# A change to a kernel

A Trainium2 kernel in raw Bass. Each change is traced through the code before it is run; then its result is given, and at the end why.

## The inputs

From the reference program:

~~~python
D_MODEL = 1024
BATCH = 1
SEQ = 512
DEPTH = 2
N_SUB = 3
HALF_STEP = 0.5
D_FF = 2816
CONV_WIDTH = 4
EPS = 1e-6
LRU_WIDTH = D_MODEL
LRU_HEADS = 8
LRU_BLOCK = LRU_WIDTH // LRU_HEADS
LRU_C = 8.0
SSD_WIDTH = D_MODEL
SSD_HEADDIM = 64
SSD_HEADS = SSD_WIDTH // SSD_HEADDIM
SSD_GROUPS = 2
SSD_STATE = 128
SSD_CHUNK = 128
SSD_CONV_DIM = SSD_WIDTH + 2 * SSD_GROUPS * SSD_STATE
HYB_SPLITS = (LRU_WIDTH, 2 * LRU_WIDTH, 2 * LRU_WIDTH + SSD_WIDTH, 2 * LRU_WIDTH + SSD_WIDTH + SSD_CONV_DIM)
HYB_IN = HYB_SPLITS[-1] + SSD_HEADS
HYB_OUT = LRU_WIDTH + SSD_WIDTH
MLSTM_WIDTH = 2 * D_MODEL
MLSTM_HEADS = 4
MLSTM_HEADDIM = MLSTM_WIDTH // MLSTM_HEADS
MLSTM_QKV_BLOCK = 4
MLSTM_CHUNK = 64
N_EVEN = (DEPTH + 1) // 2
N_ODD = DEPTH // 2
DEPTH_2 = 1
HEAD_DIM = 64
ATTN_GROUPS = ((128, 1), (512, 4), (2048, 16))
ATTN_HEADS_PER_GROUP = 4
ATTN_HEADS = ATTN_HEADS_PER_GROUP * len(ATTN_GROUPS)
ATTN_WIDTH = ATTN_HEADS * HEAD_DIM
ATTN_BLOCK = 128
ROPE_THETA = 500000.0
def setup_inputs(seed=0):
    out = dict(first_inputs(seed))
    for name, value in second_inputs(seed + 1).items():
        if name != "x":
            out[name + "_2"] = value
    return out
def setup_inputs(seed=0):
    import zlib
    import numpy as np
    out = dict(_drawn_inputs(seed))
    spreads = {}
    factors = {'lru_ba': 8.0,
     'lru_bx': 8.0,
     'ssd_conv_b': 2.992,
     'ssd_d': 3.202,
     'mlstm_conv_b': 3.139,
     'mlstm_norm_g': 2.741,
     'mlstm_skip': 4.074,
     'norm_mix_post_2': 3.839,
     'norm_ffn_pre_2': 3.513,
     'norm_ffn_post_2': 4.148,
     'iclr_a0_2': 5.989,
     'gn_w_2': 4.386,
     'gn_b_2': 8.0}
    for name, (base, spread) in spreads.items():
        noise = np.random.default_rng([zlib.crc32(name.encode()), seed]).standard_normal(out[name].shape)
        drawn = base * np.exp(spread * noise) if base else spread * noise
        out[name] = __import__('jax').numpy.asarray(drawn.astype(out[name].dtype))
    for name, factor in factors.items():
        out[name] = (out[name] * factor).astype(out[name].dtype)
    return out
~~~

## The kernel

This version passes the check below. Parts that the changes do not touch are left out, as marked.

~~~python
from contextlib import ExitStack, contextmanager, nullcontext
import numpy as np
import concourse.bass as bass
from concourse import mybir
F32 = mybir.dt.float32
F32R = mybir.dt.float32r
I32 = mybir.dt.int32
ALU = mybir.AluOpType
ACT = mybir.ActivationFunctionType
AX_X = mybir.AxisListType.X
P = 128
S = 512
NT = S // P
D = 1024
DC = D // P
FF = 2816
FC = FF // P
RING = 4
SPLIT = 2
KB_MAX = FC // 2
SLOT_BYTES = KB_MAX * P * 4
EPS = 1e-6
# ... lines 23 to 29 stand in the diff
HYB = DC + XBC + 2 * DC
CONV = 4
ML_H = 4
MLC = 2 * D // P
HC = MLC // ML_H
HEADS, HD = 12, 64
# ... lines 36 to 53 left out
    at, out = 0, {}
# ... lines 55 to 59 left out
    def __init__(self, sem):
        self.sem, self.base = sem, 0
# ... lines 62 to 64 left out
    def __init__(self, eng, count, start=0):
        self.eng, self.count, self.n, self.start = eng, count, 0, start
# ... lines 67 to 75 left out
    K.stage_sems = []
# ... lines 77 to 81 left out
    K.stage_sems = None
def open_block(K):
    K.block_scope = K.nc.Block()
    K.block = K.block_scope.__enter__()
def close_block(K):
    K.block_scope.__exit__(None, None, None)
    K.block = None
    if K.retired:
        retire(K, K.retired)
        K.retired = []
# ... lines 92 to 95 left out
def setup(nc, ctx, dram):
    K = Core()
    K.nc, K.dram, K.ctx = nc, dram, ctx
    K.top = [nc.sbuf_base]
    def at(name, shape, dtype, offset):
        return nc.alloc_sbuf_tensor_at(name, shape, dtype, offset=offset)
    def sb(name, shape, dtype=F32):
        n = int(np.prod(shape[1:])) * 4
        K.top[0] = (K.top[0] + 31) // 32 * 32
        t = at(name, shape, dtype, K.top[0])
        K.top[0] += n
        return t
    K.at, K.sb = at, sb
    K.stage_sems, K.block, K.retired = None, None, []
    def sem(name):
        if K.stage_sems is None:
            return ctx.enter_context(nc.semaphore(name))
        K.stage_sems.append(nc.alloc_semaphore(name=name))
        return K.stage_sems[-1]
    K.sem = sem
    K.count = lambda name: Count(K.sem(name))
    K.cols_at, ncols = column_map()
    K.x = sb("residual", [P, DC, S])
    K.h_at = (K.top[0] + 31) // 32 * 32
    K.h_hi = sb("h_hi", [P, DC, S], F32R)
    K.h_lo_at = (K.top[0] + 31) // 32 * 32
    K.h_lo = sb("h_lo", [P, DC, S], F32R)
    K.w_raw_at = (K.top[0] + 31) // 32 * 32
    K.w_raw = sb("w_raw", [P, RING, KB_MAX * P])
    K.w_hi_at = (K.top[0] + 31) // 32 * 32
    K.w_hi = sb("w_hi", [P, SPLIT, KB_MAX * P], F32R)
    K.w_lo_at = (K.top[0] + 31) // 32 * 32
    K.w_lo = sb("w_lo", [P, SPLIT, KB_MAX * P], F32R)
    K.cols = sb("cols", [P, ncols])
    K.consts = sb("consts", [P, NCONST])
    K.mods = sb("mods", [P, 192])
# ... lines 132 to 137 stand in the diff
    K.causal = K.consts[:, 2 * P:3 * P]
    K.ps = [nc.alloc_psum_tensor(f"bank{i}", [P, S], F32) for i in range(8)]
    K.w_loaded = [K.sem(f"w_loaded{i}") for i in range(RING)]
    K.hi_done = K.count("w_hi_done")
    K.lo_done = K.count("w_lo_done")
    K.tile_mm = K.count("tile_mm")
    K.bank_free = K.count("bank_free")
    K.ada_loaded, K.ada_base = [K.sem(f"ada_loaded{i}") for i in range(2)], 0
    K.ada_step, K.ada_mm, K.ada_out = K.count("ada_step"), K.count("ada_mm"), K.count("ada_out")
    K.sq_done, K.sq_added = K.count("sq_done"), K.count("sq_added")
# ... lines 148 to 155 stand in the diff
CONSTANTS = ["ident", "ones", "causal"]
NCONST = len(CONSTANTS) * P
def col(K, name, i=0, n=1):
    a, _ = K.cols_at[name]
    return K.cols[:, a + i:a + i + n]
# ... lines 161 to 164 left out
def split_hi(K, act, kb, slot, half, g):
    act.wait_ge(K.w_loaded[slot], 16 * (g // RING + 1) if isinstance(g, int) else (g + (RING - slot)) * (16 // RING))
    act.wait_ge(K.tile_mm.sem, g + PRIMED - 1)
    K.nc.scalar.activation(K.w_hi[:, half, 0:kb * P], K.w_raw[:, slot, 0:kb * P], ACT.Copy).then_inc(K.hi_done.sem, 1)
def split_lo(K, dve, kb, slot, half, g):
    dve.wait_ge(K.hi_done.sem, g + PRIMED + 1)
    K.nc.vector.tensor_tensor(K.w_lo[:, half, 0:kb * P], K.w_raw[:, slot, 0:kb * P],
                              K.w_hi[:, half, 0:kb * P].bitcast(F32), ALU.subtract).then_inc(K.lo_done.sem, 1)
PRIMED = 4
def rolled(eng, n, body, apart=None):
    first = 1 if apart and n > 1 else 0
# ... lines 176 to 179 left out
            body(i, False)
# ... lines 181 to 187 stand in the diff
    assert n_tiles % turn == 0 and g0 % RING == 0 and turn % RING == 0
    done0 = g0 + PRIMED
    with one_block(K) as block:
        @block.sync
        def _(sp):
# ... lines 193 to 196 left out
            for j in range(fetched, RING):
# ... lines 198 to 203 stand in the diff
                    ahead = turn * i + j + RING
# ... lines 205 to 214 left out
        def _(act):
            if head:
                head.act(act, lambda: split_hi(K, act, kb, 1 % RING, 1 % SPLIT, g0 + 1))
# ... lines 218 to 225 stand in the diff
                        split_hi(K, act, nxt[1], 0, 0, g0 + t + 1)
# ... lines 227 to 231 left out
        @block.vector
# ... lines 233 to 243 stand in the diff
                        split_lo(K, dve, nxt[1], 0, 0, g0 + t + 1)
# ... lines 245 to 250 left out
        def _(pe):
# ... lines 252 to 293 left out
            if aside:
                aside.pe_last(pe)
# ... lines 296 to 301 stand in the diff
            def _(pool):
# ... lines 303 to 316 left out
        c.base = K.tile0 + PRIMED
# ... lines 318 to 325 stand in the diff
        sp.dma_start(self.tiles[:, self.SLOT[tile], :],
                     self.K.dram["ada"][bass.ds(ADA_TILES * group + tile, 1)].rearrange("o p n -> p (o n)")).then_inc(self.K.ada_loaded[self.SLOT[tile]], 16)
# ... lines 328 to 337 left out
    def accumulate(self, dve, i, j):
        K, v = self.K, self.K.nc.vector
        for tile in self.STEP[j]:
            slot = self.SLOT[tile]
            dve.wait_ge(K.ada_loaded[slot], 32 * i + (K.ada_base + tile // 2 + 1) * 16)
# ... lines 343 to 349 stand in the diff
                    dve.wait_ge(K.ada_step.sem, K.ada_step(8 * i + n))
                    ins = v.scalar_tensor_tensor(self.acc[:], block, c, self.acc[:], ALU.mult, ALU.add)
                ins.then_inc(K.ada_step.sem, 1)
# ... lines 353 to 357 left out
    def reduce(self, pe, i):
        K = self.K
# ... lines 360 to 363 left out
        last.then_inc(K.ada_mm.sem, 1)
# ... lines 365 to 370 stand in the diff
def first_block(K, first):
# ... lines 372 to 394 stand in the diff
            for j in range(RING):
# ... lines 396 to 414 left out
        def _(dve):
# ... lines 416 to 419 left out
            v.memset(tiny[:, 3:4], 0.0).then_inc(K.ada_out.sem, 1)
# ... lines 421 to 439 stand in the diff
        @block.tensor
# ... lines 441 to 449 left out
        c.base = PRIMED
    K.ada_out.base = 1
    squares.advance()
# ... lines 453 to 492 stand in the diff
            last = mm(K.ps[self.ROW][:, t * P:(t + 1) * P], K.rs[:, t:t + 1].to_broadcast([P, P]), K.ident, start=True, stop=True)
        last.then_inc(K.rms_row.sem, 1)
    def rms_act(self, act):
        K = self.K
        act.wait_ge(K.rms_sum.sem, K.rms_sum(1))
        K.nc.scalar.activation(K.rs[:], K.ps[self.SUM][:, 0:NT], ACT.Sqrt, bias=col(K, "eps"), scale=1.0 / D).then_inc(K.rms_root.sem, 1)
    def rms_dve(self, dve):
        K, v = self.K, self.K.nc.vector
        dve.wait_ge(K.rms_root.sem, K.rms_root(1))
        v.reciprocal(K.rs[:], K.rs[:]).then_inc(K.rms_step.sem, 1)
    def rms_advance(self):
        K = self.K
# ... lines 505 to 519 stand in the diff
    def dve(self, dve, second_weights):
        K, v = self.K, self.K.nc.vector
        dve.wait_ge(K.bank_free.sem, K.bank_free(0))
# ... lines 523 to 532 stand in the diff
        for c in range(DC):
            dve.wait_ge(K.h_hi_done.sem, K.h_hi_done(c + 1))
            v.scalar_tensor_tensor(K.h_lo[:, c, :], K.t[:, c, :], self.shift[:, c:c + 1], K.h_hi[:, c, :].bitcast(F32),
# ... lines 536 to 545 stand in the diff
    with one_block(K) as block:
# ... lines 547 to 563 left out
        if store:
            @block.sync
            def _(sp):
                for c in range(DC):
                    sp.wait_ge(K.x_written.sem, K.x_written(c + 2))
                    sp.dma_start(K.dram["out"][:, c, :], K.x[:, c, :]).then_inc(store, 16)
                sp.wait_ge(store, 16 * DC)
# ... lines 571 to 606 stand in the diff
    def pe_wait(pe, i, j, t):
        if j % 2 == 0:
            pe.wait_ge(done.sem, done(2 * i + j // 2 - 1))
    def act_evac(act, i, j, t, mm_done):
# ... lines 611 to 618 left out
    def dve_evac(dve, i, j, t, mm_done):
# ... lines 620 to 627 left out
    gemm(K, w_gu, DC, 2 * FC, (w_down, KB_MAX), mm, pe_wait, act_evac, dve_evac, side=side, head=head)
    low = K.gu_lo_done(0)
    for c in (done, sil_done, guhi_done, K.gu_lo_done):
        c.base += FC
# ... lines 632 to 643 stand in the diff
    def pe_wait(pe, i, j, t):
        if j % tpo == 0:
            pe.wait_ge(free.sem, free(banks * i + j // tpo - banks + 1))
        if ready:
            ready(pe, j)
    def dve_evac(dve, i, j, t, mm_done):
# ... lines 650 to 656 stand in the diff
            o = banks * i + j // tpo
            if isinstance(o, int) and o == DC - 1:
# ... lines 659 to 666 stand in the diff
    wa, ba = K.cols_at[weights][0], K.cols_at[bias][0]
    def act_evac(act, i, j, t, mm_done):
# ... lines 669 to 675 left out
    def dve_evac(dve, i, j, t, mm_done):
# ... lines 677 to 679 left out
        for tap in range(CONV):
            at = lead - CONV + 1 + tap
            src = raw[:, bass.ds(j % 2 if ring else o, 1), at:at + S]
            w = K.cols[:, bass.ds(wa + tap * n_all + o0 + o, 1)]
            if tap == 0:
                ins = nc.vector.tensor_scalar(y, src, w, K.cols[:, bass.ds(ba + o0 + o, 1)], ALU.mult, ALU.add)
# ... lines 686 to 690 left out
def stream_out(K, w, n, nxt, act_evac, dve_evac=None, post=None, head=None, squares=None, fetched=RING, fetch=RING, aside=None, slots_free=None, ready=None, bank0=0):
    free = K.bank_free
    def mm(k, j):
        return K.h_hi[:, k, :], K.h_lo[:, k, :], bank0 + j, k == 0, k == DC - 1
    def pe_wait(pe, i, j, t):
        pe.wait_ge(free.sem, free(t - RING + 1))
        if ready:
            ready(pe, j)
    gemm(K, w, DC, n, nxt, mm, pe_wait, act_evac, dve_evac, post=post, head=head, squares=squares,
         fetched=fetched, fetch=fetch, aside=aside, slots_free=slots_free)
    free.base += n
# ... lines 702 to 727 left out
def hybrid(K, nxt, head):
    nc, d = K.nc, K.dram
    A = K.arena
    proj = K.at("proj", [P, HYB, S], F32, A)
    B = A + HYB * S * 4
# ... lines 733 to 742 left out
    XB, GATE, Z = DC, DC + XBC, DC + XBC + DC
# ... lines 744 to 766 left out
    ae, de = conv_evacs(K, raw, proj, 0, 0, "hyb_conv_w", "hyb_conv_b", DC + XBC)
    stream_out(K, d["w_hyb"][0:DC], DC, (d["w_hyb"][XB:GATE], DC), ae, de, post=dt_product, head=head)
    K.conv_step.base += CONV * DC
    ae, de = conv_evacs(K, raw, proj, XB, XB, "hyb_conv_w", "hyb_conv_b", DC + XBC)
# ... lines 771 to 778 left out
def lru(K, proj, XB, GATE, wax, wax_loaded, dt_raw, dt_mm):
    nc, d = K.nc, K.dram
    B = K.arena + HYB * S * 4
# ... lines 782 to 887 left out
def ssd(K, proj, XB, Z, B, dt):
# ... lines 889 to 891 left out
    def sb(name, shape, where=0):
        t = K.at("ssd_" + name, shape, F32, off[where])
        off[where] += (int(np.prod(shape[1:])) * 4 + 31) // 32 * 32
        return t
# ... lines 896 to 965 left out
    BC, XT, ST, Y = (0, 1), 2, 2, 3
    ps = [[K.ps[4 * g + n] for n in range(4)] for g in range(SSD_G)]
    STATES = 1 + 2 * (NT - 2)
    groups = range(SSD_G)
    with nc.Block() as block:
# ... lines 971 to 1021 left out
        def _(dve):
# ... lines 1023 to 1029 left out
            def pairs(i, last):
# ... lines 1031 to 1054 left out
                for g in groups:
                    dve.wait_ge(N["y_mm"][g], i + 1)
                    y = xdt[g][:].rearrange("p c w -> p (c w)")
                    v.scalar_tensor_tensor(y, xs[g][:], K.cols[:, bass.ds(dcol + g * SSD_PAIRS + i, 1)], ps[g][Y][:], ALU.mult, ALU.add).then_inc(N["z"][g], 1)
                    dve.wait_ge(N["z"][g], i + 1)
                    zc = proj[:, bass.ds(Z + g * SSD_PAIRS + i, 1), :]
# ... lines 1061 to 1067 stand in the diff
    lo = K.at("hyb_lo", [P, n, S], F32R, K.arena)
    B = K.arena + HYB * S * 4
    sq = K.at("hyb_sq", [P, DC, S], F32, B)
    rstd = K.at("hyb_rstd", [P, SSD_G, S], F32, B + DC * S * 4)
    sq_done, sum_done, r_done, root_done, v_done, hi_done = (K.sem(f"hyb_{k}") for k in ("sq", "sum", "r", "root", "v", "hi"))
    per = DC // SSD_G
    ng = K.cols_at["ssd_norm_g"][0]
    lo_done = [K.sem(f"hyb_lo{n}") for n in range(2)]
    with one_block(K) as block:
# ... lines 1077 to 1103 left out
        def _(dve):
# ... lines 1105 to 1110 left out
            for g in range(SSD_G):
                dve.wait_ge(root_done, g + 1)
                with dve.Fori(per * g, per * (g + 1)) as c:
                    y = proj[:, bass.ds(GATE + DC + c, 1), :]
                    v.scalar_tensor_tensor(y, y, K.cols[:, bass.ds(ng + c, 1)], rstd[:, g:g + 1, :], ALU.mult, ALU.mult).then_inc(v_done, 1)
            with dve.Fori(DC, 2 * DC) as c:
                dve.wait_ge(hi_done, c + 1)
                low(v, c).then_inc(lo_done[1], 1)
# ... lines 1119 to 1131 stand in the diff
    xm = M.xm = K.at("ml_xm", [P, MLC, ML_PAD], F32, A)
# ... lines 1133 to 1135 left out
    B = XC + (1 + MLC) * S * 4
    at = [B]
    def sb(name, shape):
        t = K.at("ml_" + name, shape, F32, at[0])
        at[0] += (int(np.prod(shape[1:])) * 4 + 31) // 32 * 32
        return t
# ... lines 1142 to 1144 left out
    M.through = sb("through", [P, MLC, 2, ML_F])
# ... lines 1146 to 1149 left out
    at[0] = rows
# ... lines 1151 to 1160 left out
    conv_act, de = conv_evacs(K, xm, xc1, 1, 0, "ml_conv_w", "ml_conv_b", MLC, ring=False, lead=ML_LEAD)
# ... lines 1162 to 1175 left out
    free = K.bank_free
    def act_evac(act, i, j, t, mm_done):
# ... lines 1178 to 1181 left out
    def dve_evac(dve, i, j, t, mm_done):
# ... lines 1183 to 1187 left out
    def ready(pe, j):
        if j == 3:
            pe.wait_ge(spread_read, ML_H)
    stream_out(K, d["w_z"], MLC, (d["w_mdown"], DC), act_evac, dve_evac, fetched=ML_FETCH, bank0=4, ready=ready,
               slots_free=lambda sp: sp.wait_ge(written, MLC))
# ... lines 1193 to 1199 stand in the diff
        self.K, self.M, self.silu = K, M, silu
        self.qk_loaded, self.gates_loaded = K.sem("ml_qk_loaded"), K.sem("ml_gates_loaded")
        M.rest_loaded = K.sem("ml_rest_loaded")
        self.fold_mm, self.summed = K.sem("ml_fold_mm"), K.count("ml_gate_weights_summed")
    def loads(self, sp):
        d, M = self.K.dram, self.M
        sp.dma_start(M.blocks[:], d["w_blocks"]).then_inc(self.gates_loaded, 16)
        sp.dma_start(M.wg[:].rearrange("p n k -> p (n k)"), d["w_gates"]).then_inc(self.gates_loaded, 16)
    def loads_last(self, sp):
        d, M = self.K.dram, self.M
        sp.dma_start(M.wqk[:], d["w_qk_t"]).then_inc(self.qk_loaded, 16)
        sp.dma_start(M.wv[:], d["w_v"]).then_inc(M.rest_loaded, 16)
        sp.dma_start(M.gates[:, 0:4 * ML_H], d["ml_gates"]).then_inc(M.rest_loaded, 16)
    def pool(self, pool):
        gp, M = self.K.nc.gpsimd, self.M
        link = Chain(pool, self.summed)
        link(gp.memset(M.through[:], 0.0))
        pool.wait_ge(self.gates_loaded, 32)
        n = 3 * MLC * ML_B
        link(gp.tensor_tensor(M.wg[:], M.wg[:], M.blocks[:, :, None].to_broadcast([P, n, 2 * ML_H]), ALU.mult))
        part = M.wg[:].rearrange("p (n o) k -> p n o k", o=ML_B)
        for o in range(1, ML_B):
            link(gp.tensor_tensor(part[:, :, 0, :], part[:, :, 0, :], part[:, :, o, :], ALU.add))
        link(gp.tensor_tensor(M.through[:, :, 0, 0:2 * ML_H], part[:, 0:MLC, 0, :], part[:, MLC:2 * MLC, 0, :], ALU.add))
        link(gp.tensor_copy(M.through[:, :, 1, 0:2 * ML_H], part[:, 2 * MLC:3 * MLC, 0, :]))
        M.through_ready = (self.summed.sem, link.n)
    def pe_last(self, pe):
        K, M = self.K, self.M
        pe.wait_ge(self.qk_loaded, 16)
        for c in range(MLC):
            last = K.nc.tensor.matmul(K.ps[4 + c // HC][:, c % HC * P:(c % HC + 1) * P], M.wqk[:, c, 1, :], M.wqk[:, c, 0, :], start=True, stop=True)
        last.then_inc(self.fold_mm, 1)
    def act_last(self, act):
        K, M = self.K, self.M
        act.wait_ge(self.fold_mm, 1)
        for n in range(ML_H):
            K.nc.scalar.activation(M.fold[:, n * HC:(n + 1) * HC, :], K.ps[4 + n][:].rearrange("p (c k) -> p c k", c=HC), ACT.Copy)
        self.silu(act, MLC)
ML_SOFTPLUS = 12 + LOG1P_TERMS
def ml_heads(K, M):
    nc, mm = K.nc, K.nc.tensor.matmul
# ... lines 1241 to 1246 left out
    sq = K.at("mlh_sq", [P, HC, S], F32, raw)
# ... lines 1248 to 1251 left out
    which, bias = M.gates[:, 0:2 * ML_H], M.gates[:, 2 * ML_H:]
# ... lines 1253 to 1255 left out
    mean, dn, rec, rr, var, sc = (M.small[:, n, 0:NT] for n in range(8, 14))
# ... lines 1257 to 1268 left out
    def e_of(sb, at=0, n=None):
# ... lines 1270 to 1517 left out
                sig(w.tensor_tensor(sc, sc, rec, ALU.mult), "scale")
# ... lines 1519 to 1550 left out
def second_block(K):
    nc, d = K.nc, K.dram
    A = K.arena
# ... lines 1554 to 1558 left out
    raw2 = K.at("shift_raw2", [P, 2, S + 1], F32, A + 8192 + 4096 + 3 * DC * S * 4)
# ... lines 1560 to 1566 stand in the diff
        pad = K.sem(f"shift_pad{n}")
        with one_block(K) as block:
            @block.vector
# ... lines 1570 to 1579 stand in the diff
            close_block(K)
# ... lines 1581 to 1601 left out
    free, merged, hi_done, lo_done = K.bank_free, K.count("merged"), K.sem("merged_hi"), K.sem("merged_lo")
    def mm(k, j):
        if k < 2:
            return o_hi[:, k, :], o_lo[:, k, :], 2 * j, k == 0, k == 1
        return r_hi[:, k - 2, :], r_lo[:, k - 2, :], 2 * j + 1, k == 2, k == 1 + DC
# ... lines 1607 to 1612 left out
    def dve_evac(dve, i, j, t, mm_done):
# ... lines 1614 to 1625 left out
    squares = Squares(K, "mix", A + 8192 + 4096, RING)
    def square_mix(dve, i, j, t, mm_done):
        dve.wait_ge(free.sem, free(t + 1))
        squares.by_dve(dve, mix[:, bass.ds(t, 1), :], t, j % 2)
# ... lines 1630 to 1636 stand in the diff
    f = K.at("ffn_out", [P, DC, S], F32, A + 2 * HF * S * 4)
# ... lines 1638 to 1640 left out
    for half in range(2):
        def act_evac(act, i, j, t, mm_done):
# ... lines 1643 to 1646 left out
        def dve_evac(dve, i, j, t, mm_done):
# ... lines 1648 to 1655 left out
        def mm(k, j):
            kc = (j % 2) * DC + k
            return u_hi[:, kc, :], u_lo[:, kc, :], j // 2, kc == 0, kc == HF - 1
# ... lines 1659 to 1671 left out
        squares = Squares(K, "ffn", K.h_at) if half else None
# ... lines 1673 to 1685 left out
    nc, free = K.nc, K.bank_free
# ... lines 1687 to 1702 left out
    at = [base]
    def sb(name, shape, dt=F32):
        t = K.at("at_" + name, shape, dt, at[0])
        at[0] += (int(np.prod(shape[1:])) * 4 + 31) // 32 * 32
        return t
# ... lines 1708 to 1863 left out
        per = 3 if wide == 2 else 1
# ... lines 1865 to 1924 left out
    at = [base]
    def sb(name, shape):
        t = K.at("rw_" + name, shape, F32, at[0])
        at[0] += (int(np.prod(shape[1:])) * 4 + 31) // 32 * 32
        return t
# ... lines 1930 to 1948 left out
    rn, rs = sb("rn", [P, NC]), sb("rs", [P, NC])
# ... lines 1950 to 2556 left out
def mod(K, layer, sub, which):
    a = layer * 72 + sub * 24 + which * 8
    return K.mods[:, a:a + 8]
def build(nc, dram, plan=None):
    with ExitStack() as ctx:
        K = setup(nc, ctx, dram)
        K.prod_done = K.count("prod_done")
        K.conv_step = K.count("conv_step")
# ... lines 2565 to 2570 left out
        K.stored = K.sem("out_stored")
        open_block(K)
# ... lines 2573 to 2601 stand in the diff
def chunks(v):
# ... lines 2603 to 2605 left out
def layout(I):
    I = {k: np.asarray(v) for k, v in I.items()}
# ... lines 2608 to 2624 left out
    row, column = np.arange(P)[:, None], np.arange(P)[None, :]
    masks = {"ident": row == column, "ones": np.ones((P, P)), "causal": row <= column}
    out["consts"] = np.concatenate([masks[n] for n in CONSTANTS], axis=1).astype(np.float32)
    ada = [I["ada_w"][0], I["ada_w"][1], I["ada_w_2"][0]]
# ... lines 2629 to 2635 left out
    gate, x_lru, z, xbc = w_in[:, :D], w_in[:, D:2 * D], w_in[:, 2 * D:3 * D], w_in[:, 3 * D:3 * D + XBC * P]
# ... lines 2637 to 2639 left out
    out["w_hout"] = tiles_of(I["hyb_w_out"][0], DC)
    up = I["mlstm_w_up"][0]
    out["w_xm"], out["w_z"] = tiles_of(up[:, :2 * D], DC), tiles_of(up[:, 2 * D:], DC)
    out["w_mdown"] = tiles_of(I["mlstm_w_down"][0], DC)
# ... lines 2644 to 2654 left out
    which = (np.arange(P)[:, None] % ML_F == np.arange(2 * ML_H)[None, :]).astype(np.float32)
# ... lines 2656 to 2672 left out
    own, sub = column <= row, (column <= row) & (column // 32 == row // 32)
# ... lines 2674 to 2698 left out
    arrays, dram = {}, {}
# ... lines 2700 to 2702 left out
        dram[name] = nc.dram_tensor(f"in_{name}", a.shape, _mybir.dt.from_np(a.dtype), kind="ExternalInput").ap()
# ... lines 2704 to 2707 left out
~~~

## The check

Each version is built for the chip and then run in the instruction-level simulator with its race detector on. The run must end, and the outputs must be finite and agree with the reference within bounds. A version can fail by a data race, a semaphore race, a deadlock, NaN or inf, wrong values, a read of memory that it has not written, or a refusal by the build. The simulator fills memory that was never written with NaN and refuses most reads of bytes that still belong to an earlier tile.

## Change 1, to the kernel above

~~~diff
--- before.py
+++ after.py
@@ -23,7 +23,8 @@
 ADA_GROUPS = (2 * 9 * D + 6 * D) // S
 ADA_FIRST = 2 * 9 * D // S
 ADA_TILES = 4
-ADA_UP_FRONT = (*range(3 * D // S), ADA_GROUPS - 1)
+ADA_UP_FRONT = 2 * D // S
+ADA_TURNS = (2 * FC + 2 * DC) // RING
 SSD_H, SSD_P, SSD_G = 16, 64, 2
 SSD_PAIRS = SSD_H // SSD_G // 2
 XBC = DC + 2 * SSD_G
@@ -132,6 +133,7 @@
     K.gain = sb("gain", [P, DC])
     K.coef = sb("coef", [P, DC])
     K.c_act = sb("c_act", [P, 16])
+    K.c_turn = sb("c_turn", [P, ADA_TURNS * DC])
     K.arena = (K.top[0] + 31) // 32 * 32
     K.ident = K.consts[:, 0:P]
     K.ones = K.consts[:, P:2 * P]
@@ -148,8 +150,10 @@
     K.rms_sum, K.rms_step, K.rms_root, K.rms_row = (K.count("rms_" + n) for n in ("sum", "step", "root", "row"))
     K.scaled, K.h_hi_done, K.h_ready, K.x_written = (K.count(n) for n in ("h_scaled", "h_hi_done", "h_ready", "x_written"))
     K.rs, K.pad4 = sb("rms_rs", [P, NT]), sb("rms_pad", [P, NT])
+    K.final_small = [sb(n, [P, NT]) for n in ("final_r", "final_both")]
     K.t = at("h_scaled", [P, DC, S], F32, K.h_lo_at)
     K.arena = (K.top[0] + 31) // 32 * 32
+    K.coef_done = K.count("coef_done")
     K.silu_done, K.gu_hi_done, K.gu_lo_done = K.count("silu_done"), K.count("gu_hi_done"), K.count("gu_lo_done")
     K.tile0 = 0
     return K
@@ -181,7 +185,7 @@
     elif n - first == 2:
         body(first, False)
     body(n - 1, True)
-def gemm(K, w, kb, n_tiles, nxt, mm, pe_wait, act_evac=None, dve_evac=None, turn=4, post=None, side=None, head=None, squares=None, fetched=RING, fetch=RING, aside=None, slots_free=None):
+def gemm(K, w, kb, n_tiles, nxt, mm, pe_wait, act_evac=None, dve_evac=None, turn=4, post=None, side=None, head=None, squares=None, fetched=RING, fetch=RING, aside=None, slots_free=None, dve_first=None):
     nc = K.nc
     g0 = K.tile0
     n = n_tiles // turn
@@ -198,6 +202,7 @@
                 load_tile(K, sp, w, kb, j, j, None)
             if aside:
                 sp.wait_ge(K.tile_mm.sem, done0)
+                sp.wait_ge(K.ada_mm.sem, K.ada_mm(0))
                 aside.loads(sp)
             def body(i, last):
                 for j in range(turn):
@@ -218,8 +223,9 @@
             def body(i, last):
                 for j in range(turn):
                     t = turn * i + j
-                    if head and isinstance(i, int) and t == 0:
-                        pass
+                    if head and isinstance(i, int) and t < 2:
+                        if t == 0:
+                            split_hi(K, act, kb, 2 % RING, 2 % SPLIT, g0 + 2)
                     elif not (last and j == turn - 1):
                         split_hi(K, act, kb, (j + 1) % RING, (j + 1) % SPLIT, g0 + t + 1)
                     elif nxt is not None:
@@ -233,11 +239,14 @@
         def _(dve):
             if head:
                 head.dve(dve, lambda: split_lo(K, dve, kb, 1 % RING, 1 % SPLIT, g0 + 1))
+            if dve_first:
+                dve_first(dve)
             def body(i, last):
                 for j in range(turn):
                     t = turn * i + j
-                    if head and isinstance(i, int) and t == 0:
-                        pass
+                    if head and isinstance(i, int) and t < 2:
+                        if t == 0:
+                            split_lo(K, dve, kb, 2 % RING, 2 % SPLIT, g0 + 2)
                     elif not (last and j == turn - 1):
                         split_lo(K, dve, kb, (j + 1) % RING, (j + 1) % SPLIT, g0 + t + 1)
                     elif nxt is not None:
@@ -296,6 +305,7 @@
         if aside:
             @block.gpsimd
             def _(pool):
+                pool.wait_ge(K.ada_mm.sem, K.ada_mm(0))
                 aside.pool(pool)
         if squares:
             @block.gpsimd
@@ -318,8 +328,9 @@
 class Modulation:
     SLOT = (0, 1, 0, 1)
     STEP = ((0, 1), (2,), (3,), ())
-    def __init__(self, K, group, c0, base):
-        self.K, self.group, self.c0 = K, group, c0
+    def __init__(self, K, group, base):
+        self.K, self.group, self.turn = K, group, 0
+        self.last = group + ADA_TURNS == ADA_GROUPS
         self.tiles = K.at(f"ada_tiles{group}", [P, 2, 2 * S], F32, base)
         self.acc = K.at(f"ada_acc{group}", [P, S], F32, base + 4 * S * 4)
     def fetch(self, sp, group, tile):
@@ -343,7 +354,10 @@
             for k in range(2):
                 n = 2 * tile + k
                 block = self.tiles[:, slot, k * S:(k + 1) * S]
-                c = K.c_act[:, self.c0 + n:self.c0 + n + 1]
+                if self.last:
+                    c = K.c_turn[:, bass.ds(DC * (i + self.turn) + n, 1)]
+                else:
+                    c = K.c_act[:, n:n + 1]
                 if n == 0:
                     ins = v.tensor_scalar(self.acc[:], block, c, None, ALU.mult)
                 else:
@@ -365,6 +379,7 @@
     def advance(self, turns):
         K = self.K
         self.group += turns
+        self.turn += turns
         K.ada_base += 2 * turns
         for c, per in ((K.ada_step, 8), (K.ada_mm, 1), (K.ada_out, 1)):
             c.base += per * turns
@@ -372,23 +387,22 @@
     nc, dram = K.nc, K.dram
     loaded, x_loaded = K.sem("inputs_loaded"), K.sem("x_loaded")
     silu_done = K.sem("c_silu_done")
-    n_up = len(ADA_UP_FRONT)
-    ada_loaded = [K.sem(f"ada_up_front{g}") for g in ADA_UP_FRONT]
+    n_up = ADA_UP_FRONT
+    ada_loaded = [K.sem(f"ada_up_front{g}") for g in range(ADA_UP_FRONT)]
     step, reduced, out = K.count("ada_up_step"), K.sem("ada_up_reduced"), K.sem("ada_up_out")
     GROUP_BYTES = ADA_TILES * 2 * S * 4
     acc = K.at("ada_up_acc", [P, n_up, S], F32, K.h_at)
     tiny = K.at("prime", [P, 8], F32, K.h_at + n_up * S * 4)
-    ada = [K.at(f"ada_up{n}", [P, ADA_TILES, 2 * S], F32, K.arena + n * GROUP_BYTES if n < n_up - 1 else K.h_at + n_up * S * 4 + 32)
-           for n in range(n_up)]
+    ada = [K.at(f"ada_up{n}", [P, ADA_TILES, 2 * S], F32, K.arena + n * GROUP_BYTES) for n in range(n_up)]
     mod_ps = K.ps[0]
-    squares = Squares(K, "first", K.arena + (n_up - 1) * GROUP_BYTES + 3 * S * 4)
+    squares = Squares(K, "first", K.arena + n_up * GROUP_BYTES)
     K.sq_added.base = PRIMED
     with nc.Block() as block:
         @block.sync
         def _(sp):
             sp.dma_start(K.cols[:], dram["cols"]).then_inc(loaded, 16)
             sp.dma_start(K.consts[:], dram["consts"]).then_inc(loaded, 16)
-            for n, g in enumerate(ADA_UP_FRONT):
+            for n, g in enumerate(range(ADA_UP_FRONT)):
                 sp.dma_start(ada[n][:], dram["ada"][ADA_TILES * g:ADA_TILES * (g + 1)].rearrange("t p n -> p t n")).then_inc(ada_loaded[n], 16)
                 if n == 1:
                     sp.dma_start(K.x[:], dram["x"]).then_inc(x_loaded, 16)
@@ -421,19 +435,22 @@
             for n, c in enumerate((K.prod_done, K.conv_step)):
                 v.memset(tiny[:, 5 + n:6 + n], 0.0).then_inc(c.sem, 2 * PRIMED)
             dve.wait_ge(silu_done, 1)
+            own = ADA_FIRST - (ADA_GROUPS - ADA_TURNS)
+            turns = K.c_turn[:].rearrange("p (t k) -> p t k", k=DC)
+            v.tensor_copy(turns[:, 0:own, :], K.c_act[:, None, 0:DC].to_broadcast([P, own, DC]))
+            v.tensor_copy(turns[:, own:, :], K.c_act[:, None, DC:2 * DC].to_broadcast([P, ADA_TURNS - own, DC]))
             link = Chain(dve, step)
-            for n, g in enumerate(ADA_UP_FRONT):
+            for n, g in enumerate(range(ADA_UP_FRONT)):
                 dve.wait_ge(ada_loaded[n], 16)
                 for k in range(2 * ADA_TILES):
                     block_k = ada[n][:, k // 2, (k % 2) * S:(k % 2 + 1) * S]
-                    c0 = (0 if g < ADA_FIRST else DC) + k
                     if k == 0:
-                        link(v.tensor_scalar(acc[:, n], block_k, K.c_act[:, c0:c0 + 1], None, ALU.mult))
+                        link(v.tensor_scalar(acc[:, n], block_k, K.c_act[:, k:k + 1], None, ALU.mult))
                     else:
-                        link(v.scalar_tensor_tensor(acc[:, n], block_k, K.c_act[:, c0:c0 + 1], acc[:, n], ALU.mult, ALU.add))
+                        link(v.scalar_tensor_tensor(acc[:, n], block_k, K.c_act[:, k:k + 1], acc[:, n], ALU.mult, ALU.add))
             split_lo(K, dve, first[1], 0, 0, 0)
             dve.wait_ge(reduced, n_up)
-            for n, g in enumerate(ADA_UP_FRONT):
+            for n, g in enumerate(range(ADA_UP_FRONT)):
                 a = K.cols_at["ada_b"][0] + 4 * g
                 v.tensor_tensor(K.mods[:, 4 * g:4 * g + 4], mod_ps[:, 4 * n:4 * n + 4], K.cols[:, a:a + 4], ALU.add).then_inc(out, 1)
             dve.wait_ge(out, n_up)
@@ -453,40 +470,51 @@
     for c in (K.prod_done, K.conv_step):
         c.base = 2 * PRIMED
 class Squares:
-    def __init__(self, K, name, base, per=2):
+    def __init__(self, K, name, base, per=2, gain=None):
         self.K, self.per = K, per
-        self.sq = K.at(f"sq_{name}", [P, 2, S], F32, base)
-        self.acc = K.at(f"sq_acc_{name}", [P, S], F32, base + 2 * S * 4)
+        self.gain = K.cols_at[gain][0] if gain else None
+        self.n = 2 if gain else 1
+        self.sq = [K.at(f"sq_{name}{n}", [P, 2, S], F32, base + 3 * n * S * 4) for n in range(self.n)]
+        self.acc = [K.at(f"sq_acc_{name}{n}", [P, S], F32, base + (3 * n + 2) * S * 4) for n in range(self.n)]
     def clear(self, pool):
-        self.K.nc.gpsimd.memset(self.acc[:], 0.0).then_inc(self.K.sq_added.sem, 1)
+        for acc in self.acc:
+            self.K.nc.gpsimd.memset(acc[:], 0.0).then_inc(self.K.sq_added.sem, 1)
     def by_act(self, act, src, o, slot):
-        act.wait_ge(self.K.sq_added.sem, self.K.sq_added(o))
-        self.K.nc.scalar.activation(self.sq[:, slot:slot + 1, :], src, ACT.Square).then_inc(self.K.sq_done.sem, 1)
+        A = self.K.nc.scalar.activation
+        act.wait_ge(self.K.sq_added.sem, self.K.sq_added(self.n * o))
+        A(self.sq[0][:, slot:slot + 1, :], src, ACT.Square).then_inc(self.K.sq_done.sem, 1)
+        if self.gain is not None:
+            A(self.sq[1][:, slot:slot + 1, :], src, ACT.Square, scale=self.K.cols[:, bass.ds(self.gain + o, 1)]).then_inc(self.K.sq_done.sem, 1)
     def by_dve(self, dve, src, o, slot):
         dve.wait_ge(self.K.sq_added.sem, self.K.sq_added(o))
-        self.K.nc.vector.tensor_tensor(self.sq[:, slot:slot + 1, :], src, src, ALU.mult).then_inc(self.K.sq_done.sem, 1)
+        self.K.nc.vector.tensor_tensor(self.sq[0][:, slot:slot + 1, :], src, src, ALU.mult).then_inc(self.K.sq_done.sem, 1)
     def add(self, pool, o, slot):
         K = self.K
-        pool.wait_ge(K.sq_done.sem, K.sq_done(o + 1))
-        pool.wait_ge(K.sq_added.sem, K.sq_added(o + 1))
-        K.nc.gpsimd.tensor_tensor(self.acc[:], self.acc[:], self.sq[:, slot, :], ALU.add).then_inc(K.sq_added.sem, 1)
+        for n in range(self.n):
+            pool.wait_ge(K.sq_done.sem, K.sq_done(self.n * o + n + 1))
+            pool.wait_ge(K.sq_added.sem, K.sq_added(self.n * o + n + 1))
+            K.nc.gpsimd.tensor_tensor(self.acc[n][:], self.acc[n][:], self.sq[n][:, slot, :], ALU.add).then_inc(K.sq_added.sem, 1)
     def advance(self):
-        self.K.sq_done.base += DC
-        self.K.sq_added.base += DC
-        self.K.sq_acc, self.K.sq_last = self.acc, self.sq[:, 1, :]
+        self.K.sq_done.base += DC * self.n
+        self.K.sq_added.base += DC * self.n
+        self.K.sq_parts = [(acc, sq[:, 1, :]) for acc, sq in zip(self.acc, self.sq)]
 class Rms:
     SUM, ROW = 4, 5
     def __init__(self, K):
-        self.K, self.acc, self.last = K, K.sq_acc, K.sq_last
+        self.K, self.parts = K, K.sq_parts
     def rms_pe(self, pe):
         K, mm = self.K, self.K.nc.tensor.matmul
         total = K.ps[self.SUM]
         pe.wait_ge(K.sq_added.sem, K.sq_added(0))
-        for t in range(NT):
-            mm(total[:, t:t + 1], self.acc[:, t * P:(t + 1) * P], K.ones[:, 0:1], start=t == 0, stop=False, skip_group_check=True)
+        for n, (acc, _) in enumerate(self.parts):
+            for t in range(NT):
+                a = n * NT + t
+                mm(total[:, a:a + 1], acc[:, t * P:(t + 1) * P], K.ones[:, 0:1], start=a == 0, stop=False, skip_group_check=True)
         pe.wait_ge(K.sq_done.sem, K.sq_done(0))
-        for t in range(NT):
-            last = mm(total[:, t:t + 1], self.last[:, t * P:(t + 1) * P], K.ones[:, 0:1], start=False, stop=True, skip_group_check=True)
+        for n, (_, end) in enumerate(self.parts):
+            for t in range(NT):
+                a = n * NT + t
+                last = mm(total[:, a:a + 1], end[:, t * P:(t + 1) * P], K.ones[:, 0:1], start=False, stop=True, skip_group_check=True)
         last.then_inc(K.rms_sum.sem, 1)
         pe.wait_ge(K.rms_step.sem, K.rms_step(1))
         for t in range(NT):
@@ -505,15 +533,15 @@
         for c in (K.rms_sum, K.rms_step, K.rms_root, K.rms_row):
             c.base += 1
 class Modulated(Rms):
-    def __init__(self, K, gain, scale, shift, gate, half):
+    def __init__(self, K, gain, scale, shift):
         super().__init__(K)
-        self.gain, self.scale, self.shift, self.gate, self.half = gain, scale, shift, gate, half
+        self.gain, self.scale, self.shift = gain, scale, shift
     def pe(self, pe):
         self.rms_pe(pe)
     def act(self, act, second_weights):
         K = self.K
+        self.rms_act(act)
         second_weights()
-        self.rms_act(act)
         for c in range(DC):
             act.wait_ge(K.scaled.sem, K.scaled(c + 1))
             K.nc.scalar.activation(K.h_hi[:, c, :], K.t[:, c, :], ACT.Identity, bias=self.shift[:, c:c + 1]).then_inc(K.h_hi_done.sem, 1)
@@ -523,10 +551,9 @@
         if K.x_written.base:
             dve.wait_ge(K.x_written.sem, K.x_written(0))
         v.scalar_tensor_tensor(K.gain[:], self.scale, 1.0, self.gain, ALU.add, ALU.mult).then_inc(K.x_written.sem, 1)
-        v.tensor_scalar(K.coef[:], self.gate, 1.0, self.half, ALU.add, ALU.mult).then_inc(K.x_written.sem, 1)
         self.rms_dve(dve)
         second_weights()
-        dve.wait_ge(K.x_written.sem, K.x_written(2))
+        dve.wait_ge(K.x_written.sem, K.x_written(1))
         dve.wait_ge(K.rms_row.sem, K.rms_row(1))
         for c in range(DC):
             v.scalar_tensor_tensor(K.t[:, c, :], K.x[:, c, :], K.gain[:, c:c + 1], K.ps[self.ROW][:], ALU.mult, ALU.mult).then_inc(K.scaled.sem, 1)
@@ -536,10 +563,66 @@
                                    ALU.add, ALU.subtract).then_inc(K.h_ready.sem, 1)
     def advance(self):
         self.rms_advance()
-        self.K.x_written.base += 2
+        self.K.x_written.base += 1
         for c in (self.K.scaled, self.K.h_hi_done, self.K.h_ready):
             c.base += DC
-def norm(K, name, src, gain, gate=None, squares=None, store=None):
+class FinalModulated(Modulated):
+    OWN = 6
+    def __init__(self, K, gain, scale, shift, final, row):
+        super().__init__(K, gain, scale, shift)
+        self.final, self.row = final, row
+        self.own_root, self.own_r, self.own_row, self.own_copied, self.own_scaled = (K.sem(f"final_{n}") for n in ("root", "r", "row", "row_copied", "scaled"))
+        self.r, self.both = K.final_small
+    def pe(self, pe):
+        K, mm = self.K, self.K.nc.tensor.matmul
+        self.rms_pe(pe)
+        for t in range(NT):
+            last = mm(K.ps[self.OWN][:, t * P:(t + 1) * P], self.r[:, t:t + 1].to_broadcast([P, P]), K.ident, start=True, stop=True)
+        last.then_inc(self.own_row, 1)
+    def rms_act(self, act):
+        K, A = self.K, self.K.nc.scalar.activation
+        act.wait_ge(K.rms_sum.sem, K.rms_sum(1))
+        A(self.r[:], K.ps[self.SUM][:, 0:NT], ACT.Sqrt, bias=col(K, "eps"), scale=1.0 / D).then_inc(self.own_root, 1)
+        act.wait_ge(self.own_r, 3)
+        A(K.rs[:], self.both[:], ACT.Sqrt, bias=col(K, "eps"), scale=1.0 / D).then_inc(K.rms_root.sem, 1)
+    def rms_dve(self, dve):
+        K, v = self.K, self.K.nc.vector
+        v.tensor_tensor(K.gain[:], K.gain[:], self.final, ALU.mult).then_inc(K.x_written.sem, 1)
+        dve.wait_ge(self.own_root, 1)
+        v.reciprocal(self.r[:], self.r[:]).then_inc(self.own_r, 1)
+        dve.wait_ge(self.own_r, 1)
+        v.tensor_tensor(self.both[:], self.r[:], K.ps[self.SUM][:, NT:2 * NT], ALU.mult).then_inc(self.own_r, 1)
+        dve.wait_ge(self.own_r, 2)
+        v.tensor_tensor(self.both[:], self.both[:], self.r[:], ALU.mult).then_inc(self.own_r, 1)
+        dve.wait_ge(K.rms_root.sem, K.rms_root(1))
+        v.reciprocal(K.rs[:], K.rs[:]).then_inc(self.own_r, 1)
+        dve.wait_ge(self.own_r, 4)
+        v.tensor_tensor(K.rs[:], K.rs[:], self.r[:], ALU.mult).then_inc(K.rms_step.sem, 1)
+        dve.wait_ge(K.x_written.sem, K.x_written(2))
+    def act(self, act, second_weights):
+        super().act(act, second_weights)
+        act.wait_ge(self.own_row, 1)
+        self.K.nc.scalar.activation(self.row[:], self.K.ps[self.OWN][:], ACT.Copy).then_inc(self.own_copied, 1)
+    def loads(self, sp):
+        pass
+    def loads_last(self, sp):
+        pass
+    def pe_last(self, pe):
+        pass
+    def act_last(self, act):
+        pass
+    def pool(self, pool):
+        K = self.K
+        pool.wait_ge(self.own_copied, 1)
+        pool.wait_ge(K.scaled.sem, K.scaled(DC))
+        for c in range(DC):
+            K.nc.gpsimd.tensor_tensor(K.x[:, c, :], K.x[:, c, :], self.row[:], ALU.mult).then_inc(self.own_scaled, 1)
+            pool.wait_ge(self.own_scaled, c + 1)
+            K.nc.gpsimd.tensor_scalar(K.x[:, c, :], K.x[:, c, :], self.final[:, c:c + 1], None, ALU.mult)
+    def advance(self):
+        super().advance()
+        self.K.x_written.base += 1
+def norm(K, name, src, gain, gate, squares=None, store=None):
     nc = K.nc
     rms = Rms(K)
     t = K.t
@@ -571,36 +654,27 @@
         @block.vector
         def _(dve):
             v = nc.vector
-            if gate is None:
-                v.tensor_copy(K.gain[:], gain).then_inc(K.x_written.sem, 1)
-            else:
-                v.tensor_tensor(K.gain[:], gain, gate, ALU.mult).then_inc(K.x_written.sem, 1)
+            v.tensor_tensor(K.gain[:], gain, gate, ALU.mult).then_inc(K.x_written.sem, 1)
             rms.rms_dve(dve)
             dve.wait_ge(K.rms_row.sem, K.rms_row(1))
             dve.wait_ge(K.x_written.sem, K.x_written(1))
             for c in range(DC):
-                dst = K.x if gate is None else t
-                ins = v.scalar_tensor_tensor(dst[:, c, :], src[:, c, :], K.gain[:, c:c + 1], K.ps[rms.ROW][:], ALU.mult, ALU.mult)
-                if gate is None:
-                    ins.then_inc(K.x_written.sem, 1)
-                    continue
-                ins.then_inc(K.scaled.sem, 1)
+                v.scalar_tensor_tensor(t[:, c, :], src[:, c, :], K.gain[:, c:c + 1], K.ps[rms.ROW][:], ALU.mult, ALU.mult).then_inc(K.scaled.sem, 1)
                 dve.wait_ge(K.scaled.sem, K.scaled(c + 1))
                 v.tensor_tensor(K.x[:, c, :], K.x[:, c, :], t[:, c, :], ALU.add).then_inc(K.x_written.sem, 1)
     rms.rms_advance()
     K.x_written.base += DC + 1
-    if gate is not None:
-        K.scaled.base += DC
+    K.scaled.base += DC
     if squares:
         squares.advance()
-def swiglu(K, name, w_gu, w_down, nxt, head, ada=None):
+def swiglu(K, name, w_gu, w_down, nxt, head, gate, ada=None, double=False):
     nc = K.nc
     sil_done, guhi_done = K.silu_done, K.gu_hi_done
     gu_hi = K.at(f"{name}_gu_hi", [P, FC, S], F32R, K.arena)
     gu_lo = K.at(f"{name}_gu_lo", [P, FC, S], F32R, K.arena + FC * S * 4)
     sil = K.at(f"{name}_sil_t", [P, 2, S], F32, K.arena + 2 * FC * S * 4)
     prod = K.at(f"{name}_prod_t", [P, 2, S], F32, K.arena + 2 * FC * S * 4 + 2 * S * 4)
-    side = Modulation(K, ada[0], ada[1], K.arena + 2 * FC * S * 4 + 4 * S * 4) if ada else None
+    side = Modulation(K, ada, K.arena + 2 * FC * S * 4 + 4 * S * 4) if ada else None
     done = K.prod_done
     def mm(k, j):
         return K.h_hi[:, k, :], K.h_lo[:, k, :], j, k == 0, k == DC - 1
@@ -632,12 +706,11 @@
     def mm2(k, j):
         kc = (j % 2) * KB_MAX + k
         return gu_hi[:, kc, :], gu_lo[:, kc, :], j // 2, kc == 0, kc == FC - 1
-    project(K, w_down, KB_MAX, 2, mm2, nxt, lambda o: (K.coef[:, bass.ds(o, 1)]),
-            Squares(K, name, K.h_at), side=side if ada and ada[2] > 2 * FC // RING else None,
+    project(K, w_down, KB_MAX, 2, mm2, nxt, gate, 0.5, Squares(K, name, K.h_at, gain="final_g" if double else None), side=side,
             ready=lambda pe, j: pe.wait_ge(K.gu_lo_done.sem, low + FC - 1 + j % 2))
 def root_table(K, act):
     K.nc.scalar.activation(K.pad4[:], K.consts[:, 0:NT], ACT.Sqrt)
-def project(K, w, kb, tpo, mm, nxt, coef, squares, turn=4, side=None, ready=None):
+def project(K, w, kb, tpo, mm, nxt, gate, half, squares, turn=4, side=None, ready=None):
     nc = K.nc
     banks = turn // tpo
     free = K.bank_free
@@ -650,7 +723,7 @@
         if j % tpo == tpo - 1:
             o = banks * i + j // tpo
             dve.wait_ge(K.tile_mm.sem, mm_done)
-            nc.vector.scalar_tensor_tensor(K.x[:, bass.ds(o, 1), :], K.ps[j // tpo][:, None, :], coef(o), K.x[:, bass.ds(o, 1), :],
+            nc.vector.scalar_tensor_tensor(K.x[:, bass.ds(o, 1), :], K.ps[j // tpo][:, None, :], K.coef[:, bass.ds(o, 1)], K.x[:, bass.ds(o, 1), :],
                                            ALU.mult, ALU.add).then_inc(free.sem, 1)
     def act_evac(act, i, j, t, mm_done):
         if j % tpo == tpo - 1:
@@ -659,8 +732,13 @@
                 root_table(K, act)
             act.wait_ge(free.sem, free(o + 1))
             squares.by_act(act, K.x[:, bass.ds(o, 1), :], o, j // tpo % 2)
-    gemm(K, w, kb, DC * tpo, nxt, mm, pe_wait, act_evac, dve_evac, turn=turn, side=side, squares=squares)
+    def coefficients(dve):
+        dve.wait_ge(free.sem, free(0))
+        nc.vector.tensor_scalar(K.coef[:], gate, 1.0, half, ALU.add, ALU.mult).then_inc(K.coef_done.sem, 1)
+        dve.wait_ge(K.coef_done.sem, K.coef_done(1))
+    gemm(K, w, kb, DC * tpo, nxt, mm, pe_wait, act_evac, dve_evac, turn=turn, side=side, squares=squares, dve_first=coefficients)
     free.base += DC
+    K.coef_done.base += 1
 def conv_evacs(K, raw, dst, dst0, o0, weights, bias, n_all, ring=True, lead=CONV - 1):
     nc, free = K.nc, K.bank_free
     steps = K.conv_step
@@ -1061,7 +1139,7 @@
                     v.tensor_tensor(zc, zc, y[:, None, :], ALU.mult).then_inc(N["y"][g], 1)
             one_hot(0)
             rolled(dve, SSD_PAIRS, pairs)
-def hybrid_out(K, proj, GATE, nxt):
+def hybrid_out(K, proj, GATE, nxt, gate):
     nc = K.nc
     n = 2 * DC
     hi = K.at("hyb_hi", [P, n, S], F32R, K.h_at)
@@ -1119,13 +1197,13 @@
     def mm(k, j):
         kc = (j % 2) * DC + k
         return hi[:, kc, :], lo[:, kc, :], j // 2, kc == 0, kc == n - 1
-    project(K, K.dram["w_hout"], DC, 2, mm, nxt, lambda o: K.coef[:, bass.ds(o, 1)], Squares(K, "hyb", K.arena + n * S * 4),
+    project(K, K.dram["w_hout"], DC, 2, mm, nxt, gate, 1.0, Squares(K, "hyb", K.arena + n * S * 4),
             ready=lambda pe, j: (pe.wait_ge(r_done, 2 * SSD_G), pe.wait_ge(lo_done[j % 2], DC)))
 ML_LEAD = CONV
 ML_PAD = S + ML_LEAD
 ML_FETCH = 2
 ML_AT = [sum(S - n * P for n in range(sb)) for sb in range(NT)]
-def mlstm(K, nxt, head):
+def mlstm(K, nxt, head, gate):
     nc, d = K.nc, K.dram
     A = K.arena
     M = Core()
@@ -1193,7 +1271,7 @@
     def mm(kk, j):
         kc = (j % 2) * DC + kk
         return hi[:, kc, :], lo[:, kc, :], j // 2, kc == 0, kc == MLC - 1
-    project(K, d["w_mdown"], DC, 2, mm, nxt, lambda o: K.coef[:, bass.ds(o, 1)], Squares(K, "ml", K.h_at),
+    project(K, d["w_mdown"], DC, 2, mm, nxt, gate, 1.0, Squares(K, "ml", K.h_at),
             ready=lambda pe, j: pe.wait_ge(lo_done, (j % 2 + 1) * DC))
 class MlFold:
     def __init__(self, K, M, silu):
@@ -1560,7 +1638,8 @@
     lora = p1[:, 0:2, :]
     m = [K.mods[:, 144 + 8 * n:152 + 8 * n] for n in range(6)]
     sh1, sc1, gt1, sh2, sc2, gt2 = m
-    head = Modulated(K, col(K, "mix_pre", 0, 8), sc1, sh1, gt1, 1.0)
+    row = K.at("final_row", [P, S], F32, A + 100 * 1024)
+    head = FinalModulated(K, col(K, "mix_pre", 0, 8), sc1, sh1, col(K, "final_g", 0, 8), row)
     mu0 = K.cols_at["shift_mu"][0]
     shifted = K.count("shifted")
     for n, (w, n_tiles, raw, dst, o0, nxt) in enumerate((("w_attn", 2 + QKV, raw1, p1, 0, "w_rkv"), ("w_rkv", 3 * DC, raw2, rkv, 2 + QKV, "w_gate2"))):
@@ -1570,10 +1649,10 @@
             def _(dve):
                 nc.vector.memset(raw[:, :, 0:1], 0.0).then_inc(pad, 1)
                 if n == 0:
-                    nc.vector.memset(K.pad4[:], 0.0).then_inc(shifted.sem, 4)
+                    nc.vector.memset(row[:, 0:1], 0.0).then_inc(shifted.sem, 4)
                     shifted.base = 4
         ae, de = shift_evacs(K, raw, dst, mu0 + o0, shifted)
-        stream_out(K, d[w], n_tiles, (d[nxt], DC), ae, de, head=head if n == 0 else None,
+        stream_out(K, d[w], n_tiles, (d[nxt], DC), ae, de, head=head if n == 0 else None, aside=head if n == 0 else None,
                    fetched=RING if n == 0 else RWKV_FETCH, fetch=RWKV_FETCH)
         shifted.base += 2 * n_tiles
         if n == 0:
@@ -1630,7 +1709,7 @@
     stream_out(K, d["w_out2"], DC, (d["w_ff10"], DC), act_out(K, mix, 0, ACT.Copy), square_mix, squares=squares,
                ready=lambda pe, j: pe.wait_ge(lo_done, DC))
     norm(K, "n2p", mix, col(K, "mix_post", 0, 8), gate=gt1, squares=Squares(K, "x2", K.h_at + 4 * S * 4))
-    head = Modulated(K, col(K, "ffn_pre", 0, 8), sc2, sh2, gt2, 1.0)
+    head = Modulated(K, col(K, "ffn_pre", 0, 8), sc2, sh2)
     HF = FF2 // 2
     u_hi = K.at("u_hi", [P, HF, S], F32R, A)
     u_lo = K.at("u_lo", [P, HF, S], F32R, A + HF * S * 4)
@@ -2573,29 +2652,27 @@
         for n, step in enumerate(plan):
             nxt = next((heads[k] for k in plan[n + 1:] if k in heads), None)
             if step == "final":
-                norm(K, "nf", K.x, col(K, "final_g", 0, 8), squares=Squares(K, "nf", K.h_at + 4 * S * 4))
                 continue
             if step == "b2":
                 second_block(K)
                 continue
             layer, sub = {"f00": (0, 0), "hyb": (0, 1), "f01": (0, 2), "f10": (1, 0), "ml": (1, 1), "f11": (1, 2)}[step]
-            head = Modulated(K, col(K, "norm_g", layer * 24 + sub * 8, 8), mod(K, layer, sub, 1), mod(K, layer, sub, 0),
-                             mod(K, layer, sub, 2), 0.5 if step[0] == "f" else 1.0)
+            head = Modulated(K, col(K, "norm_g", layer * 24 + sub * 8, 8), mod(K, layer, sub, 1), mod(K, layer, sub, 0))
+            gate = mod(K, layer, sub, 2)
             if step == "hyb":
                 with stage(K):
                     mixed = hybrid(K, nxt, head)
                 open_block(K)
                 with stage(K):
-                    hybrid_out(K, *mixed, nxt)
+                    hybrid_out(K, *mixed, nxt, gate)
             elif step == "ml":
                 with stage(K):
-                    mlstm(K, nxt, head)
+                    mlstm(K, nxt, head, gate)
             else:
                 s = sub // 2
                 turns = 2 * FC // RING + 2 * DC // RING
-                ada = {"f00": (len(ADA_UP_FRONT) - 1, 0, turns), "f01": (len(ADA_UP_FRONT) - 1 + turns, 0, turns),
-                       "f10": (ADA_FIRST, DC, ADA_GROUPS - 1 - ADA_FIRST)}.get(step)
-                swiglu(K, step, d[f"gu{layer}{s}"], d[f"dn{layer}{s}"], nxt, head, ada)
+                ada = {"f00": ADA_UP_FRONT, "f01": ADA_UP_FRONT + turns, "f10": ADA_GROUPS - turns}.get(step)
+                swiglu(K, step, d[f"gu{layer}{s}"], d[f"dn{layer}{s}"], nxt, head, gate, ada, double=step == "f11")
 def tiles_of(w, kb):
     k, n = w.shape
     return np.ascontiguousarray(w.reshape(k // P // kb, kb, P, n // P, P).transpose(3, 0, 2, 1, 4)).reshape(-1, P, kb * P)
~~~

### Trace

1. The diff, in order:
- `ADA_UP_FRONT` becomes a count of 4. `ADA_TURNS` = (44+16)/4 = 15.
- Setup adds `c_turn` (480 B), `final_small` (two [P,4] tiles) and `coef_done`.
- `gemm` gains `dve_first` and an `ada_mm` wait for asides. Under a head, the split of tile 2 moves from t=1 to t=0.
- `Modulation` takes scalars from `c_turn` in its last user.
- `first_block` has 4 groups, and its squares move to arena+65536.
- `Squares` can keep two sums. `Rms` sums them into bank 4, columns 0:4 and 4:8.
- `Modulated` drops the gate, and ACT takes the root before the second split.
- New `FinalModulated` uses bank 6, five semaphores, `row`, `K.gain` and `K.x`.
- `norm` always has a gate. `project` computes `K.coef` itself.
- `second_block` uses the new head, also as an aside. `build` drops the final norm and renumbers `ada`.

2. Are all modulation groups made in time? `ADA_GROUPS`=48 and `ADA_FIRST`=36. Groups 0..3 come up front, f00 makes 4..18, f01 makes 19..33 and f10 makes 33..47. Group 33 is made twice from the same layer, with the same value. The f00 gate is columns 16..23, groups 4 and 5, made in turns 0 and 1 of its first gemm and read in the second. The f01 gate is columns 64..71, groups 16 and 17, from f00. f11 needs groups 30..35, complete after f10. Coverage closes.

3. Is the right scalar used? `own` = 36-33 = 3. f10 turns 0..2 read `c_act` columns 0..7 and turns 3..14 read columns 8..15. `advance` puts `turn` at 11 before `project`; i=3 gives turn 14, and 8*14+7=119 is the last column of 120. Both copies into `c_turn` follow the `silu_done` wait, and `with nc.Block()` ends before f10. Closed.

4. First-block memory: four groups of 16384 B end at arena+65536, and squares end at arena+71680. f00's `gu_lo` spans 45056..90112 and overlaps them. It can be written only after the first matmuls, which need `h`, which needs the sums PE has already read. The chain rms_sum, root, step, row, scaled orders it.

5. Can the moved split deadlock? At t=0 `split_hi` for g0+2 waits `tile_mm >= g0+5`, which is tile 0 finished, releasing half 0. Tile 0 uses splits already made, and tile 1's split was made inside the head. At t=1 nothing is split; t=2 splits tile 3 and waits g0+6, tile 1 done. `split_lo` waits the matching `hi_done`. ACT's new order (root, then second split) matches DVE's `rms_dve`, then `second_weights`. No cycle.

6. Two-sum `Squares` in f11: `clear` gives 2 increments, and adds for o=0..6 give 14, so 16 = `DC * self.n`. `by_act` at o waits 2*o; at o=2 that is 4, both clears and both adds of o=0, so slot 0 is free. The add for (o,n) waits `sq_done` 2o+n+1, ending at 14 for o=6; PE waits for 16. Tiles take 12288 B at `h_at`, inside the 16384 B of `h_hi`. Counts close.

7. `coefficients` waits `free(0)`, writes `K.coef`, increments `coef_done` and waits `coef_done(1)` before any reader on the same DVE. So this code puts a semaphore between a Vector write and a Vector read. `norm` does so too, with `x_written(1)` for `K.gain`.

8. `FinalModulated` on DVE, in issue order. `Modulated.dve` issues `v.scalar_tensor_tensor(K.gain[:], self.scale, 1.0, self.gain, ...)` with an increment of `x_written`. The next line is `self.rms_dve(dve)`, now the override, whose first instruction is `v.tensor_tensor(K.gain[:], K.gain[:], self.final, ALU.mult)`. Is there a wait between them? The `x_written(0)` wait stands before the first one and asks only for earlier work. The `x_written(1)` wait in `Modulated.dve` comes after `rms_dve` returns, and `x_written(2)` ends `rms_dve`. Between write and read stands nothing: no wait, no other Vector instruction. In the base class the first reader of `K.gain` was the `K.t` loop, behind the wait; the override puts a reader ahead of it.

9. Does queue order excuse it? The Trainium skill's VectorE page says the drain does not make a same-engine read-after-write safe: with no semaphore between consecutive Vector ops stale values were measured, while a semaphore or an intervening op removed them. Both are [P,8] operations on the same 32 bytes, the tightest case. Both also write `K.gain`. The access pair is unordered on every schedule.

10. Remaining parts of the new head. `r`: ACT root, `own_root`, reciprocal (own_r 1), product with `ps[4]` columns 4:8 (2), second product (3), ACT waits 3, reciprocal of `rs` (own_r 4), product into `rs`. Each has its wait. PE reads `r` for bank 6 after `rms_step`. The math agrees: r²·mean((g·x)²) is the mean square of the normalised input, and gain includes `final`.

11. The Pool aside waits `own_copied` and `scaled(DC)` before writing `K.x`, and puts `own_scaled` between the two operations on each chunk. `row` is copied by ACT after `own_row`. The last `tensor_scalar` of each chunk has no increment, but `close_block(K)` is printed after the loop's n=0 gemm. Who else uses arena+102400 in that stage is left out. The space total cannot be formed because `ncols` is not printed; persistent growth is about 0.5 KiB.

12. Weighing. Groups, scalars, split order, square counts and the new norm's arithmetic close. One fault stands: the read and rewrite of `K.gain` in `FinalModulated.rms_dve` directly after its write on the same engine, with the wait placed too late. It does not depend on timing. A race detector, in a kernel that elsewhere waits on its own engine's semaphores, is forecast to report it as a data race in the second block's head. If unreported, the values would most likely be right.

Verdict before the run: it fails with a data race (chance of passing: 12 in 100).

### Result

The version failed with a data race.

~~~text
RaceCondition: Single-core race (core 0)
READ(gain_58) without proper synchronization with prior op WRITE(gain_58) which is DVE instruction #1743, but this READ is only synchronized with DVE instructions through #1740.
Prior Instruction I-13334 : DVE TensorScalarPtr wait:S[x_written]>=6 out=[dt.float32@gain_58_set:[[8, 128], [1, 8]]] in=[dt.float32@mods_57_set+152:[[192, 128], [1, 8]], 1, dt.float32@cols_55_set+248:[[652, 128], [1, 8]]] op0=AluOpType.add reverse0=False op1=AluOpType.mult reverse1=False apply_transpose=False is_tensor_scalar_addr=False is_scalar_tensor_tensor=True is_tensor_tensor_scan=False negate_second_output=False  update:S[x_written]++1
Current Instruction I-13335 : DVE TensorTensor out=[dt.float32@gain_58_set:[[8, 128], [1, 8]]] in=[dt.float32@gain_58_set:[[8, 128], [1, 8]], dt.float32@cols_55_set+240:[[652, 128], [1, 8]]] op=AluOpType.mult  update:S[x_written]++1
~~~

## Trying a fix

Step 8 found this: I-13334 is the write of `K.gain` in `Modulated.dve`, and I-13335 is the override's first multiply, synchronized only through #1740 when it needs #1743. The multiply needs `x_written(1)` in front of it, after the first write's increment.

~~~diff
--- before.py
+++ after.py
@@ -588,4 +588,5 @@
     def rms_dve(self, dve):
         K, v = self.K, self.K.nc.vector
+        dve.wait_ge(K.x_written.sem, K.x_written(1))
         v.tensor_tensor(K.gain[:], K.gain[:], self.final, ALU.mult).then_inc(K.x_written.sem, 1)
         dve.wait_ge(self.own_root, 1)
~~~

The base stands at 6, so the new wait asks for 7, which the first gain write supplies by itself; no deadlock follows. It orders both the read and the rewrite. The later waits for 7 and 8 still hold, and `advance` adds 2. No memory is added. The remaining risk is that the race hid a later fault: the Pool rewrite of `K.x`, the bytes of `row`, or the final values. Their printed waits close, so a pass is likely. Chance of passing: 83 in 100.

The patched version passed the check.

The run confirms that the wait for 7 removes the reported race and that no later fault fails this check; the patched version was not run on a chip. The patch cures the fault by ordering both the read and the rewrite of `K.gain`, and gives up no part of the change. The forecast covers only printed waits: some of the other users of the bytes under `row` stand in left-out lines.

## Why change 1 failed

The rule that decides the case comes from the Trainium skill's VectorE page: queue order and the drain do not make a same-engine read-after-write safe. Before the change, the first reader of `K.gain` was the `K.t` loop, behind the base class's own wait. The page measured a writer's last roughly 32 bf16 columns read stale; these 8 fp32 columns are all tail, so a chip would likely read stale gain too (not run).

The trace in hindsight. The forecast was right. Steps 8 and 9 decided it, and both hold: the unwaited pair on `K.gain`, then the rule about the drain. Step 12's "the values would most likely be right" was a guess; for a chip the VectorE page's measurements point the other way, and no run shows it. The use of the bytes under `row` rested on left-out lines, as did the adds stopping at o=6; the patched version keeps both and passes the check. The trace named no second fault, and the run showed none.

To carry over. When a subclass override puts a new first reader of a buffer inside a method that the base class calls before its wait, check that the wait for the write's increment precedes that reader, even on the same Vector queue.
